# A change to a kernel

A Trainium2 kernel in Tile. Each change is traced through the code before it is run; then its result is given, and at the end why.

## The inputs

From the reference program:

~~~python
D_MODEL = 1024
BATCH = 1
SEQ = 256
DEPTH = 2
GRID_W = 64
CTX_LEN = 256
HEAD_DIM = 64
MIX_WIDTH = 1024
N_MOD = 9
FFN_HIDDEN = 2816
NORM_EPS = 1e-6
FOURIER_GROUPS = 4
FOURIER_WIDTH = FOURIER_GROUPS * HEAD_DIM
GLA_HEADS = 6
GLA_DK = 64
GLA_DV = 128
GLA_GATE_RANK = 16
GLA_TAU = 16.0
GLA_CHUNK = 64
CONV_GROUPS = 4
CONV_WIDTH = CONV_GROUPS * HEAD_DIM
CONV_TAPS = 3
DIFF_HEADS = 6
DIFF_DV = 2 * HEAD_DIM
Q_BLOCK = 128
ROPE_THETA = 10000.0
ROPE_AXIS_DIM = HEAD_DIM // 2
N_EVEN = (DEPTH + 1) // 2
N_ODD = DEPTH // 2
EVEN_SPLITS = (FOURIER_WIDTH, GLA_HEADS * GLA_DK, GLA_HEADS * GLA_DK, GLA_HEADS * GLA_DV, GLA_HEADS * GLA_DV, GLA_GATE_RANK, GLA_GATE_RANK)
EVEN_IN = sum(EVEN_SPLITS)
ODD_SPLITS = (CONV_WIDTH, CONV_WIDTH, CONV_WIDTH, DIFF_HEADS * 2 * HEAD_DIM, DIFF_HEADS * 2 * HEAD_DIM, DIFF_HEADS * DIFF_DV)
ODD_IN = sum(ODD_SPLITS)
N_MIXERS = 2
RET_QK_DIM = 256
RET_HEADS = D_MODEL // RET_QK_DIM
RET_V_DIM = 2 * RET_QK_DIM
RET_CHUNK = 128
def setup_inputs(seed=0):
    out = dict(first_inputs(seed))
    for name, value in second_inputs(seed + 1).items():
        if name != "x":
            out[name + "_2"] = value
    return out
def setup_inputs(seed=0):
    import zlib
    import numpy as np
    out = dict(_drawn_inputs(seed))
    spreads = {}
    factors = {'ada_b': 2.928,
     'norm_ffn1': 4.454,
     'norm_ffn2': 4.954,
     'gla_gate_b': 6.765,
     'gla_norm': 5.666,
     'conv_b': 187.438,
     'lambda_q1': 8.0,
     'lambda_k1': 8.0,
     'lambda_q2': 3.47,
     'diff_norm': 25.463,
     'rel_bias_2': 5.267}
    for name, (base, spread) in spreads.items():
        noise = np.random.default_rng([zlib.crc32(name.encode()), seed]).standard_normal(out[name].shape)
        drawn = base * np.exp(spread * noise) if base else spread * noise
        out[name] = jnp.asarray(drawn.astype(out[name].dtype))
    for name, factor in factors.items():
        out[name] = (out[name] * factor).astype(out[name].dtype)
    return out
~~~

## The kernel

This version passes the check below. Parts that the changes do not touch are left out, as marked.

~~~python
import math
from contextlib import ExitStack
import numpy as np
import concourse.bass as bass
import concourse.tile as tile
from concourse import mybir
from concourse.masks import make_identity
F32 = mybir.dt.float32
F32R = mybir.dt.float32r
BF16 = mybir.dt.bfloat16
I32 = mybir.dt.int32
AF = mybir.ActivationFunctionType
# ... lines 13 to 16 left out
P = 128
T = 256
T2 = 512
KD = 8
# ... lines 21 to 30 left out
def _build(ctx, tc, nc, A, out):
    ctx.enter_context(tc.manual_schedule())
    cp = ctx.enter_context(tc.tile_pool(name="cp", bufs=1))
    wp = ctx.enter_context(tc.tile_pool(name="wp", bufs=3))
    tp = ctx.enter_context(tc.tile_pool(name="tp", bufs=2))
# ... lines 36 to 38 left out
    V, S, G, PE = nc.vector, nc.scalar, nc.gpsimd, nc.tensor
    def pa(name):
        return psA.tile([P, T2], F32, tag="mm", name=name)
    def pb(name):
        return psB.tile([P, T2], F32, tag="sm", name=name)
    def act(out, in_, func=AF.Copy, **kw):
        S.activation(out=out, in_=in_, func=func, **kw)
    def tt(out, a, b, op):
        V.tensor_tensor(out=out, in0=a, in1=b, op=op)
    def gtt(out, a, b, op):
        G.tensor_tensor(out=out, in0=a, in1=b, op=op)
    def stt(out, a, s, b, op0, op1, **kw):
        V.scalar_tensor_tensor(out=out, in0=a, scalar=s, in1=b, op0=op0, op1=op1, **kw)
    def ts(out, a, s1, s2, op0, op1=None):
        if op1 is None:
            V.tensor_scalar(out=out, in0=a, scalar1=s1, scalar2=None, op0=op0)
        else:
            V.tensor_scalar(out=out, in0=a, scalar1=s1, scalar2=s2, op0=op0, op1=op1)
    K = {"clk": 0.0}
# ... lines 58 to 68 stand in the diff
                bg.remove(self)
# ... lines 70 to 75 stand in the diff
                j.step()
    def settle(jobs):
        jobs = [j for j in jobs if j.live]
        while jobs:
            for j in jobs:
                j.step()
            jobs = [j for j in jobs if j.live]
    def mm(out, lhsT, rhs, start=True, stop=True):
        PE.matmul(out, lhsT, rhs, start=start, stop=stop)
        n = out.shape[-1]
        K["clk"] += max(n, 256) / 2400.0 if lhsT.dtype == F32R else max(4 * n, 512) / 2400.0
# ... lines 87 to 90 left out
    def split(hi, lo, src):
        act(hi, src)
        tt(lo, src, hi.bitcast(F32), ALU.subtract)
# ... lines 94 to 98 left out
    zhi = cp.tile([P, KD, T2], F32R, name="zhi")
    zlo = cp.tile([P, KD, T2], F32R, name="zlo")
# ... lines 101 to 121 left out
    plan = []
    def plan_k(first, n):
        for i in range(n):
            plan.append((A["wk"][first + i], 2048))
    def plan_out(i, order):
        for d, hh in order:
            plan.append((A["wo"][i, d, hh], 1408))
    whole = [(d, hh) for d in range(KD) for hh in range(2)]
    def plan_ffn_halves(first, i):
        for hh in range(2):
# ... lines 132 to 137 stand in the diff
    plan_k(80, 12 + 4)
    plan_k(96, NF)
    plan_out(3, whole)
    plan_k(118, 24)
    for d in range(KD):
        plan.append((A["wr"][d], 2048))
# ... lines 144 to 148 left out
    RAW, SPL = 2, 3
    W = {"raw": {}, "spl": {}, "dma": 0, "split": 0, "use": 0, "freed": 0}
    def w_dma():
        i = W["dma"]
        ap, n = plan[i]
        t = wp.tile([P, 2048], F32, tag="raw", name=f"raw{i}", bufs=RAW)
        nc.sync.dma_start(out=t[:, 0:n], in_=ap)
        W["raw"][i] = t
        W["dma"] += 1
    def w_split():
        i = W["split"]
        n = plan[i][1]
        t = W["raw"].pop(i)
        hi = wp.tile([P, 2048], F32R, tag="whi", name=f"whi{i}", bufs=SPL)
        lo = wp.tile([P, 2048], F32R, tag="wlo", name=f"wlo{i}", bufs=SPL)
        split(hi[:, 0:n], lo[:, 0:n], t[:, 0:n])
        W["spl"][i] = (hi, lo)
        W["split"] += 1
    def pump():
        while W["dma"] < min(len(plan), W["split"] + RAW):
            w_dma()
        while W["split"] < min(len(plan), W["freed"] + SPL):
            w_split()
            while W["dma"] < min(len(plan), W["split"] + RAW):
                w_dma()
    class Chunk:
        def __init__(self, i, cols):
            hi, lo = W["spl"].pop(i)
# ... lines 177 to 179 left out
    def wget(cols=256, ahead=True):
        if ahead:
            pump()
        i = W["use"]
        if i >= W["split"]:
            pump()
        W["use"] += 1
        return Chunk(i, cols)
    def wfree():
        W["freed"] += 1
    mod = [cp.tile([P, 2, 72], F32, name=f"mod{l}") for l in range(2)]
    amul = cp.tile([P, 2, 3, 2, KD], F32, name="amul")
    ghalf = cp.tile([P, 2, 2, 2, KD], F32, name="ghalf")
    def mcol(l, c, s, j):
        return mod[l][:, c, s * 8 + j: s * 8 + j + 1]
    def acol(l, n, c, j):
        return amul[:, l, n, c, j:j + 1]
    units = [(l, s, j) for l in range(2) for s in range(2 if l == 0 else 0, 9) for j in range(8)]
    M = {"pos": 0, "fetched": 0}
    def cond(pool):
        cc = pool.tile([P, 2, 1024], F32, tag="cc", name="cc")
        src = A["cc"]
        nc.gpsimd.dma_start(out=cc, in_=bass.AP(tensor=src.tensor, offset=src.offset, ap=[[0, P], [1024, 2], [1, 1024]]))
        act(cc, cc, AF.Silu)
        M["cc"] = cc
    def mod_steps(pool, n, last):
        for _ in range(n):
            i = M["pos"]
            if i >= last:
                return
            while M["fetched"] < min(last, i + 3):
# ... lines 211 to 221 left out
                V.tensor_tensor_reduce(out=jk, in0=t, in1=M["cc"][:, c], scale=1.0, scalar=0.0,
                                       op0=ALU.mult, op1=ALU.add, accum_out=mcol(l, c, s, j))
# ... lines 224 to 234 left out
    SEG = {0: slice(0, T), 1: slice(T, T2)}
    ALL = slice(0, T2)
    LAT = slice(0, T)
    def rstd(srcs, scale, eps):
        n = len(srcs)
        st = pb("stat")
        for i, group in enumerate(srcs):
            for q, a in enumerate(group):
                mm(st[:, i:i + 1], a, ones[:, 0:1], q == 0, q == len(group) - 1)
        ms = tp.tile([P, 8], F32, tag="ms", name="ms")
        ts(ms[:, 0:n], st[:, 0:n], scale, eps, ALU.mult, ALU.add)
        r = tp.tile([P, 8], F32, tag="rs", name="rs")
        gtt(r[:, 0:n], ms[:, 0:n], mhalf[:, 0:n], ALU.pow)
        return r
    def bcast(r, n):
        rb = pb("rb")
# ... lines 251 to 256 stand in the diff
            self.acc = tp.tile([P, T2], F32, tag="acc", name="acc", bufs=1)
            self.last = tp.tile([P, T2], F32, tag="sq7", name="sq7", bufs=1)
            self.jobs = {}
            self.apply = apply or self.modulated
        def add(self, j, sl):
            n = sl.stop - sl.start
            if j == 0:
                act(self.acc[:, sl], h[:, j, sl], AF.Square)
            elif j < 7:
                q = tp.tile([P, T2], F32, tag="sq", name="sq")
                act(q[:, 0:n], h[:, j, sl], AF.Square)
                if j < 6:
                    gtt(self.acc[:, sl], self.acc[:, sl], q[:, 0:n], ALU.add)
                else:
                    tt(self.acc[:, sl], self.acc[:, sl], q[:, 0:n], ALU.add)
            else:
                act(self.last[:, sl], h[:, j, sl], AF.Square)
                for c in range(2):
                    if SEG[c].start >= sl.start and SEG[c].stop <= sl.stop:
                        self.jobs[c] = Job(self.chain(c), 1.4)
        def chain(self, c):
            o = c * T
            r = rstd([[self.acc[:, o + i * P:o + (i + 1) * P], self.last[:, o + i * P:o + (i + 1) * P]] for i in range(2)],
# ... lines 280 to 292 stand in the diff
    def feat(ps, w, t, sl, yhi=None, ylo=None, ks=range(KD), first=True, last=True):
        yhi, ylo = (zhi, zlo) if yhi is None else (yhi, ylo)
        ks = list(ks)
        for k in ks:
            mm3(ps[:, sl], w.hi[:, k, t * P:(t + 1) * P], w.lo[:, k, t * P:(t + 1) * P],
                yhi[:, k, sl], ylo[:, k, sl], first and k == ks[0], last and k == ks[-1])
            tick()
    def tok(ps, w, q):
        for k in range(KD):
            mm3(ps, zhi[:, k, q * P:(q + 1) * P], zlo[:, k, q * P:(q + 1) * P], w.hi[:, k], w.lo[:, k], k == 0, k == KD - 1)
            tick()
    def f_item(ps, w, t, sl):
        n = ps[:, sl]
        return lambda k: (n, (w.hi[:, k, t * P:(t + 1) * P], zhi[:, k, sl]), (w.lo[:, k, t * P:(t + 1) * P], zhi[:, k, sl]),
                          (w.hi[:, k, t * P:(t + 1) * P], zlo[:, k, sl]))
# ... lines 308 to 310 left out
    def kouter(items, k0=0, k1=KD):
# ... lines 312 to 328 left out
    def ffn512(l, which, norm, nxt, side, begin=None):
        pss = begin() if begin else None
        with tc.tile_pool(name="fp", bufs=2) as fp, tc.tile_pool(name="ap", bufs=1) as ap:
            for hh in range(2):
# ... lines 333 to 335 left out
                if hh == 0:
                    if pss is None:
                        ws = [wget(ahead=False), wget(ahead=False)]
                        pss = [(pa("pg"), pa("pu")) for _ in ws]
# ... lines 340 to 348 left out
                while f < HF:
                    w = wget()
                    pg, pu = pa("pg"), pa("pu")
# ... lines 352 to 357 left out
                def drain(ps, j, c):
                    stt(h[:, j, SEG[c]], ps[:, SEG[c]], ghalf[:, l, which, c, j:j + 1], h[:, j, SEG[c]], ALU.mult, ALU.add)
                for j in range(KD - 1 if hh else KD):
                    w = wget(P)
                    ps = pa("po")
                    feat(ps, w, 0, ALL, ghi, glo, range(HF))
                    wfree()
                    for c in range(2):
                        drain(ps, j, c)
                    if hh:
                        nxt.add(j, ALL)
# ... lines 369 to 376 stand in the diff
                    wfree()
    def ffn256(begin, drain):
        with tc.tile_pool(name="fp", bufs=2) as fp:
            ghi = fp.tile([P, NF, T], F32R, tag="ghi", name="ghi", bufs=1)
            glo = fp.tile([P, NF, T], F32R, tag="glo", name="glo", bufs=1)
            ws = [wget(ahead=False), wget(ahead=False)]
            pss = [(pa("pg"), pa("pu")) for _ in ws]
            begin()
            kouter([f_item(pss[i][t], ws[i], t, LAT) for i in range(2) for t in range(2)])
            for f in range(NF):
                if f >= 2:
                    w = wget()
                    pg, pu = pa("pg"), pa("pu")
                    feat(pg, w, 0, LAT)
                    feat(pu, w, 1, LAT)
                else:
                    pg, pu = pss[f]
                wfree()
                gate_tile(fp, pg, pu, ghi, glo, f, LAT)
            for j in range(KD):
                ps = pa("po")
                for hh in range(2):
                    w = wget(P)
                    feat(ps, w, 0, LAT, ghi[:, hh * HF:(hh + 1) * HF], glo[:, hh * HF:(hh + 1) * HF], range(HF), hh == 0, hh == 1)
                    wfree()
                drain(j, ps)
    def even_mixer(norm):
        ep = ectx.enter_context(tc.tile_pool(name="ep", bufs=1))
        Lt = ep.tile([P, GLA_H, T2], F32, tag="L", name="Lt")
        Mt = ep.tile([P, GLA_H, T2], F32, tag="M", name="Mt")
# ... lines 407 to 417 stand in the diff
        nc.gpsimd.dma_start(out=scm, in_=A["smask"])
        attm = [[ep.tile([P, 4, P], F32, tag=f"attm{c}{d}", name=f"attm{c}{d}") for d in range(2)] for c in range(2)]
        for c in range(2):
            for d in range(2):
# ... lines 422 to 436 stand in the diff
        for c in range(2):
            for q in range(2):
                act(vt[:, 2 * c + q, 0:T], pv[c][q][:, LAT])
        def gates():
            yield 0.5
            for hd in range(GLA_H):
                pl = pb("pl")
                mm(pl, gw[:, hd], zg)
# ... lines 445 to 447 left out
                yield 0.6
            for hd in range(GLA_H):
                act(Lt[:, hd], Lt[:, hd], AF.Ln, bias=1.0)
                tt(Mt[:, hd], Mt[:, hd], Lt[:, hd], ALU.subtract)
                V.tensor_tensor_scan(out=Lt[0:64, hd], data0=scm[0:64], data1=Mt[0:64, hd], initial=0.0, op0=ALU.mult, op1=ALU.add)
# ... lines 453 to 460 stand in the diff
            for e in range(2):
                hd = 2 * p + e
                eb = ep.tile([P, T2], F32, tag="eb", name="eb", bufs=2)
                enb = ep.tile([P, T2], F32, tag="enb", name="enb", bufs=2)
# ... lines 465 to 467 left out
                for d in range(2):
                    dst = slice(64 * d, 64 * d + 64)
                    stt(qd[dst, e], pq[src], 0.125, eb[dst], ALU.mult, ALU.mult)
                    tt(kd[dst, e], pk[src], enb[dst], ALU.mult)
# ... lines 472 to 477 left out
            jobs = [None, None]
            def unit(c):
                sl = SEG[c]
# ... lines 481 to 500 left out
                kwT = ep.tile([P, 4, P], F32, tag="kwT", name="kwT", bufs=2)
# ... lines 502 to 521 left out
                po = pb("o")
                for e in range(2):
                    hd = 2 * p + e
                    for q in range(2):
# ... lines 526 to 528 left out
                        mm(o, vl, attm[c][1][:, 2 * e + q], False, False)
                        for n in (2 * q, 2 * q + 1):
                            mm(po[:, e * T + n * 64:e * T + (n + 1) * 64], Sn[c][:, e, n],
                               qd[:, e, c * T + n * 64:c * T + (n + 1) * 64], False, n == 2 * q + 1)
                og = ep.tile([P, T2], F32, tag="og", name="og", bufs=1)
                act(og, po, AF.Copy, scale=gla_g)
                sq = ep.tile([P, T2], F32, tag="sqo", name="sqo", bufs=1)
                act(sq, po, AF.Square)
                yield 1.6
                r = rstd([[sq[:, i * P:(i + 1) * P]] for i in range(4)], 1.0 / 128, 1e-6)
# ... lines 539 to 544 stand in the diff
        job = None
        for p in range(3):
            if p > 0:
                wv = wget()
                for t2 in range(2):
                    ps = pa("pv")
                    for q in range(2):
# ... lines 552 to 568 stand in the diff
                ps = pa("zr")
                feat(ps, w, t, ALL)
                hd = 2 * i + t
                sz = ep.tile([P, T2], F32, tag="eb", name="sz", bufs=2)
                act(sz, ps, AF.Silu)
                if i == 2:
# ... lines 575 to 580 stand in the diff
        nc.gpsimd.dma_start(out=cs, in_=A["f_cs"])
        ct = ep.tile([P, 2, 2, T], F32, tag="kd", name="ct")
        nc.gpsimd.dma_start(out=ct, in_=A["f_ct"])
        for t in range(2):
            ps = pa("pf")
            feat(ps, w, t, ALL)
            act(zf[:, t], ps)
        wfree()
        for hd in range(GLA_H):
            split(zhi[:, 2 + hd], zlo[:, 2 + hd], Yt[:, hd])
# ... lines 591 to 603 left out
    def odd_mixer(norm):
# ... lines 605 to 619 left out
        def rope(ps, hi, lo):
            xs = op.tile([P, T], F32, tag="xs", name="xs")
            act(xs, ps)
            sw = op.tile([P, T], F32, tag="sw", name="sw")
            V.stream_shuffle(sw, xs, [(i + 16) % 32 for i in range(32)])
            t1 = op.tile([P, T], F32, tag="t1", name="t1")
            gtt(t1, xs, ropc[:, 0], ALU.mult)
            tt(sw, sw, ropc[:, 1], ALU.mult)
            tt(sw, sw, t1, ALU.add)
            split(hi, lo, sw)
        def attn(hd, khi, klo, qhi, qlo, i):
            for qt in range(2):
                pss = []
                sm = op.tile([P, 8], F32, tag="smx", name="smx", bufs=4)
                for s in range(2):
                    r = slice(64 * s, 64 * s + 64)
                    ps = pb("sc")
                    qs = slice(qt * P, (qt + 1) * P)
                    mm3(ps, qhi[r, i, qs], qlo[r, i, qs], khi[r, i], klo[r, i], True, True)
                    V.tensor_reduce(out=sm[:, s:s + 1], in_=ps, axis=AX.X, op=ALU.max)
                    pss.append(ps)
                ts(sm[:, 2:4], sm[:, 0:2], -0.125, None, ALU.mult)
                es = []
                for s in range(2):
# ... lines 644 to 655 stand in the diff
                aT = op.tile([P, 4, P], F32, tag="aT", name="aT")
                act(aT, pt)
                if qt == 0:
                    po = pb("oo")
                yield 1.0
                for kt in range(4):
                    mm(po[:, qt * P:(qt + 1) * P], vt[:, kt, hd * P:(hd + 1) * P], aT[:, kt], kt == 0, kt == 3)
            og = op.tile([P, T], F32, tag="og", name="og")
            act(og, po[:, LAT], AF.Copy, scale=dg)
# ... lines 665 to 669 left out
            rb = bcast(r, 2)
# ... lines 671 to 674 left out
        job = None
        for i in range(3):
# ... lines 677 to 681 left out
            if i == 0:
                pv = [[pa("pv"), pa("pv")], [pb("pv"), pb("pv")]]
                for c in range(2):
                    norm.finish(c)
                    kouter([f_item(pk[t], wk, t, SEG[c]) for t in range(2)] +
                           [t_item(pv[c][q][:, LAT], wv, 2 * c + q) for q in range(2)])
                for c in range(2):
                    for q in range(2):
                        act(vt[:, 2 * c + q, 0:T], pv[c][q][:, LAT])
                wfree()
                wfree()
            else:
# ... lines 694 to 699 stand in the diff
            if i > 0:
                for c in range(2):
                    ps = pa("pv")
                    for q in range(2):
# ... lines 704 to 717 stand in the diff
        yhi, ylo = zhi[:, :, T:T2], zlo[:, :, T:T2]
        zc = op.tile([P, 2, T], F32, tag="zc", name="zc", bufs=1)
        w = wget()
        for t in range(2):
            ps = pa("pc")
            feat(ps, w, t, LAT)
            act(zc[:, t], ps[:, LAT])
        wfree()
        u = op.tile([P, 2, T + 2], F32, tag="u", name="u", bufs=1)
        G.memset(u[:, :, 0:1], 0.0)
# ... lines 728 to 753 left out
    def retention(begin):
# ... lines 755 to 762 left out
        def rope(dst, a, b):
            c, s = rt[:, 0], rt[:, 1]
            t = rp.tile([P, 2, T], F32, tag="rtmp", name="rtmp")
            tt(dst[:, 0], a, c, ALU.mult)
            tt(t[:, 0], b, s, ALU.mult)
            tt(dst[:, 1], a, s, ALU.mult)
            tt(t[:, 1], b, c, ALU.mult)
            tt(dst[:, 0], dst[:, 0], t[:, 0], ALU.subtract)
            tt(dst[:, 1], dst[:, 1], t[:, 1], ALU.add)
        def head(hd, qr, kr, v, sg):
# ... lines 773 to 783 left out
            for b in range(2):
                py = pb("y")
                for e in range(2):
                    vs = slice((2 * b + e) * P, (2 * b + e + 1) * P)
# ... lines 788 to 796 left out
            rb = bcast(r, 2)
# ... lines 798 to 802 left out
        job = None
        for hd in range(4):
            qk = []
            ws = [wget(ahead=hd > 0), wget(ahead=hd > 0)]
            if hd == 0:
                pss = [[pa("pqk"), pa("pqk")] for _ in range(2)]
                begin()
                kouter([f_item(pss[i][t], ws[i], t, LAT) for i in range(2) for t in range(2)])
            for i in range(2):
                if hd > 0:
                    ps = pa("pqk")
                    for t in range(2):
                        feat(ps[:, t * T:(t + 1) * T], ws[i], t, LAT)
                wfree()
                d = rp.tile([P, 2, T], F32, tag=f"qr{i}", name=f"qr{i}")
                if hd > 0:
                    rope(d, ps[:, 0:T], ps[:, T:T2])
                else:
                    rope(d, pss[i][0][:, LAT], pss[i][1][:, LAT])
                qk.append(d)
            v = rp.tile([P, 2, T2], F32, tag="rv", name="rv")
# ... lines 824 to 834 stand in the diff
                ts(v[:, q], v[:, q], vs[:, q, 3:4], None, ALU.subtract)
            sg = rp.tile([P, 4, T], F32, tag="rsg", name="rsg")
            for i in range(2):
                w = wget()
                for t in range(2):
                    ps = pa("pj")
                    feat(ps, w, t, LAT)
                    act(sg[:, 2 * i + t], ps[:, LAT], AF.Silu)
                wfree()
            if job:
                job.finish()
            job = Job(head(hd, qk[0], qk[1], v, sg))
# ... lines 847 to 850 left out
    class LN:
        def __init__(self, X, i, pool, out=None):
            self.X, self.i, self.pool, self.out = X, i, pool, out
            self.acc = pool.tile([P, T], F32, tag="lacc", name="lacc")
# ... lines 855 to 857 left out
        def tile(self, j, ps):
            X = self.X
            stt(X[:, j], X[:, j], ALPHA, ps, ALU.mult, ALU.add)
            if j == 1:
                tt(self.acc, X[:, 0], X[:, 1], ALU.add)
            elif 1 < j < 7:
                tt(self.acc, self.acc, X[:, j], ALU.add)
            if j == 6:
                self.job = Job(self.center(), 1.2)
            if j == 7:
                self.job.finish()
                self.sub(7)
                self.job = Job(self.chain(), 0.0)
# ... lines 871 to 881 left out
        def sub(self, j):
            X = self.X
            tt(X[:, j], X[:, j], self.m[:, 0:T], ALU.subtract)
            act(self.sq[:, j], X[:, j], AF.Square)
        def chain(self):
            X, i, pool = self.X, self.i, self.pool
# ... lines 888 to 899 left out
            rb = pb("lrb")
# ... lines 901 to 917 left out
        def finish(self):
            self.job.finish()
    def bias_lines():
        with tc.tile_pool(name="bp", bufs=1) as bp:
# ... lines 922 to 935 left out
    def dilated(begin, lines):
# ... lines 937 to 948 left out
        def quad(n, q, k, v):
            for hq in range(4):
# ... lines 951 to 962 left out
                V.tensor_tensor_reduce(out=e[:, 0:3], in0=p0[:, 0:384].rearrange("p (g t) -> p g t", g=3),
                                       in1=bs[:, :, 0:P][:, :, ::-1], accum_out=sm[:, 0:1], **kw)
                V.tensor_tensor_reduce(out=e[:, 3:7].rearrange("p (g a) t -> p g (a t)", g=2), in0=p1[0].rearrange("p (g t) -> p g t", g=2),
                                       in1=bs[:, 0:2][:, :, ::-1], accum_out=sm[:, 1:2], **kw)
                V.tensor_tensor_reduce(out=e[:, 7:9].rearrange("p a t -> p (a t)"), in0=p1[1][:, 0:T],
                                       in1=bs[:, 2][:, ::-1], accum_out=sm[:, 2:3], **kw)
                tt(sm[:, 1:2], sm[:, 1:2], sm[:, 2:3], ALU.max)
# ... lines 970 to 981 stand in the diff
                    for i in range(n_):
                        PE.transpose(pt[:, i * P:(i + 1) * P], e[:, 4 * b + i], ident)
                    if b % 2 == 0:
# ... lines 985 to 991 stand in the diff
                for g in range(3):
                    vg = v[:, :, g, hq * 64:(hq + 1) * 64]
                    mm(o[:, 0:P], vg[:, 0], pT[:, g], g == 0, g == 2)
                for g in range(3):
                    vg = v[:, :, g, hq * 64:(hq + 1) * 64]
                    mm(o[:, P:T], vg[:, 0], pT[:, 3 + 2 * g], g == 0, False)
                    mm(o[:, P:T], vg[:, 1], pT[:, 4 + 2 * g], False, g == 2)
                if hq % 2 == 1:
                    split(yhi[:, 2 * n + tl], ylo[:, 2 * n + tl], po[:, LAT])
                yield 0.2
        job = None
        for n in range(4):
# ... lines 1004 to 1006 left out
            for g in range(3):
                ws = [wget(ahead=n + g > 0), wget(ahead=n + g > 0)]
                if n + g == 0:
                    pss = [[pa("pqk"), pa("pqk")] for _ in range(2)]
                    begin()
                    kouter([f_item(pss[i][t], ws[i], t, LAT) for i in range(2) for t in range(2)])
                for i, dst in enumerate((q, k)):
                    if n + g > 0:
                        ps = pa("pqk")
                        for t in range(2):
                            feat(ps[:, t * T:(t + 1) * T], ws[i], t, LAT)
                        act(dst[:, g], ps.rearrange("p (a t) -> p a t", a=2), AF.Copy, scale=0.125 if i == 0 else 1.0)
                    else:
# ... lines 1020 to 1025 stand in the diff
                    tok(ps[:, t * T:(t + 1) * T], w, t)
                wfree()
                act(v[:, :, g], ps.rearrange("p (a t) -> p a t", a=2))
            if job:
                job.finish()
            job = Job(quad(n, q, k, v), 0.8)
        return yhi, ylo, job
    def start(norm):
        with tc.tile_pool(name="sp", bufs=1) as sp:
# ... lines 1035 to 1038 left out
            def fetch(j):
                t = sp.tile([P, KD, T], F32, tag="ad0", name=f"ad{j}", bufs=3)
                nc.sync.dma_start(out=t, in_=A["ada0"][j])
                ads.append(t)
            def gather(j):
                pm = pb("pm")
                V.memset(pm[:, 0:T], 0.0)
                for k in range(KD):
                    g = 32 * (k % 4)
                    mm(pm[g:g + 2, 0:T], cT[:, k], ads[j][:, k], k < 4, k >= 4)
                sb = sp.tile([P, T], F32, tag="pms", name="pms", bufs=2)
                act(sb, pm[:, 0:T])
                return pm, sb
            def spread(j, pm, sb):
                for i in range(2):
                    mm(pm[:, T + 2 * i:T + 2 * i + 2], sb[:, i * P:(i + 1) * P], sel)
                ts(mod[0][:, :, j], pm[:, T:T + 2], modb[:, 0, j:j + 1], None, ALU.add)
                ts(amul[:, 0, 0, :, j], pm[:, T + 2:T + 4], b1[:, j:j + 1], gains[:, 0, j:j + 1], ALU.add, ALU.mult)
            fetch(0)
            w_dma()
            fetch(1)
            w_dma()
            fetch(2)
            for j in range(KD):
                norm.add(j, ALL)
            for job in list(norm.jobs.values()):
                bg.remove(job)
            srcs = [[norm.acc[:, i * P:(i + 1) * P], norm.last[:, i * P:(i + 1) * P]] for i in range(4)]
            r = rstd(srcs, 1.0 / 1024, 1e-6)
            g0 = gather(0)
            rb = bcast(r, 4)
            rs = sp.tile([P, T2], F32, tag="rsb", name="rsb")
            act(rs, rb)
            ws = [wget(), wget(), wget()]
            pss = [(pa("pg"), pa("pu")), (pa("pg"), pa("pu")), (pb("pg"), pb("pu"))]
            items = [f_item(pss[i][t], ws[i], t, ALL) for i in range(3) for t in range(2)]
            spread(0, *g0)
            for j in range(KD):
                for c in range(2):
                    norm.modulated(c, j, rs[:, SEG[c]])
                if j + 1 < KD:
                    g0 = gather(j + 1)
                    if j + 3 < KD:
                        fetch(j + 3)
                for it in items:
                    ps, a, b, d = it(j)
                    mm(ps, *a, j == 0, False)
                    mm(ps, *b, False, False)
                    mm(ps, *d, False, j == KD - 1)
                if j + 1 < KD:
                    spread(j + 1, *g0)
        return pss
    norm = RMS(0, 0, SH1)
    nxt = RMS(0, 1, SHM)
    ffn512(0, 0, norm, nxt, lambda pool, n: mod_steps(pool, n, 56), begin=lambda: start(norm))
    norm = nxt
    ectx = ExitStack()
    even_mixer(norm)
    norm = RMS(0, 2, SH2)
    def mixed(ps, j, c):
        stt(h[:, j, SEG[c]], ps[:, SEG[c]], mcol(0, c, GM, j), h[:, j, SEG[c]], ALU.mult, ALU.add)
# ... lines 1100 to 1115 stand in the diff
        wfree()
    ectx.close()
    nxt = RMS(1, 0, SH1)
    ffn512(0, 1, norm, nxt, lambda pool, n: mod_steps(pool, n, 112))
    norm, nxt = nxt, RMS(1, 1, SHM)
    ffn512(1, 0, norm, nxt, lambda pool, n: mod_steps(pool, n, 128))
    norm = nxt
    ectx = ExitStack()
    yhi, ylo, tail = odd_mixer(norm)
    norm = RMS(1, 2, SH2)
    ws = [wget(), wget()]
    pss = [pa("po") for _ in range(4)]
# ... lines 1128 to 1131 left out
    for i in range(4):
        w = ws[i] if i < 2 else wget()
        for t in range(2):
            j = 2 * i + t
            ps = pss[j] if i < 2 else pa("po")
            feat(ps, w, t, LAT, yhi, ylo, range(6 if i < 2 else 0, KD), i >= 2, True)
            stt(h[:, j, LAT], ps[:, LAT], mcol(1, 0, GM, j), h[:, j, LAT], ALU.mult, ALU.add)
            norm.add(j, LAT)
        wfree()
    ectx.close()
# ... lines 1142 to 1148 stand in the diff
        nxt.add(j, LAT)
    ffn256(lambda norm=norm: norm.finish(0), drain1)
    norm = nxt
    lp = ctx.enter_context(tc.tile_pool(name="lp", bufs=1))
    lines = bias_lines()
    ectx = ExitStack()
    yh, job = retention(lambda norm=norm: norm.finish(0))
    ln = LN(X, 0, lp)
    ws = [wget(P), wget(P)]
    pss = [pa("po"), pa("po")]
# ... lines 1159 to 1168 left out
        ps = pss[j] if j < 2 else pa("po")
# ... lines 1170 to 1176 left out
    yhi, ylo, job = dilated(ln2.finish, lines)
    ln = LN(X, 2, lp)
    ws = [wget(), wget()]
    pss = [pa("po") for _ in range(4)]
# ... lines 1181 to 1271 left out
def _pack(inp):
    a = {k: np.asarray(v) for k, v in inp.items()}
    A = {}
# ... lines 1275 to 1284 left out
    A["lngb"] = fm(ln.reshape(8, 1024))
    gb = a["gla_gate_b"][0].reshape(2, GLA_H, 64).transpose(0, 2, 1).reshape(P, GLA_H)
    cw = a["conv_w"][0].reshape(3, 2, P).transpose(2, 1, 0).reshape(P, 6)
    cb = a["conv_b"][0].reshape(2, P).T
    A["smallc"] = np.concatenate([a["gla_norm"].reshape(P, 1), a["diff_norm"].reshape(P, 1), cw, cb, gb], 1)
    A["lamv"] = np.stack([a["lambda_q1"][0], a["lambda_q2"][0], a["lambda_k1"][0], a["lambda_k2"][0]], 1)
    ev = a["even_w_in"][0]
    zf, zq, zk, zv, zr, zgf, zgb = np.split(ev, np.cumsum([256, 384, 384, 768, 768, 16]), axis=1)
    vqk = np.concatenate([zv.reshape(1024, 3, 256), zq.reshape(1024, 3, P), zk.reshape(1024, 3, P)], 2).reshape(1024, -1)
    ev = np.concatenate([vqk, zr, zf], 1)
# ... lines 1295 to 1301 stand in the diff
    A["gw"] = gw.reshape(48, GLA_H, P)
    od = a["odd_w_in"][0]
    zb, zc, zx, oq, ok, ov = np.split(od, np.cumsum([256, 256, 256, 768, 768]), axis=1)
    kvq = np.concatenate([w.reshape(1024, 3, 256) for w in (ok, ov, oq)], 2).reshape(1024, -1)
    od = np.concatenate([kvq, zc, zx, zb], 1)
    rw = a["ret_w_in_2"][0]
    rq, rk, rv, rg = np.split(rw, [1024, 2048, 4096], axis=1)
    eo = lambda w: w.reshape(1024, 4, 128, 2).transpose(0, 1, 3, 2).reshape(1024, 4, 256)
    rw = np.concatenate([eo(rq), eo(rk), rv.reshape(1024, 4, 512), rg.reshape(1024, 4, 512)], 2).reshape(1024, -1)
    at = a["attn_w_in_2"][0].reshape(1024, 3, 3, 4, 256).transpose(0, 3, 2, 1, 4).reshape(1024, -1)
# ... lines 1312 to 1327 left out
    A = {k: nc.dram_tensor(k + "_dram", v.shape, F32, kind="ExternalInput").ap() for k, v in arrays.items()}
# ... lines 1329 to 1334 left out
~~~

## The check

Each version is built for the chip and then run in the instruction-level simulator with its race detector on. The run must end, and the outputs must be finite and agree with the reference within bounds. A version can fail by a data race, a semaphore race, a deadlock, NaN or inf, wrong values, a read of memory that it has not written, or a refusal by the build. The simulator fills memory that was never written with NaN and refuses most reads of bytes that still belong to an earlier tile. Tile gives a tile its slot at its first write; tiles of one tag take their slots in the order in which the code first writes them, while other ready work may be reordered; a deadlock over slots is found when the kernel is built.

## Change 1, to the kernel above

~~~diff
--- before.py
+++ after.py
@@ -58,11 +58,14 @@
     bg = []
     class Job:
         def __init__(self, gen, delay=0.0):
-            self.gen, self.wake, self.live = gen, K["clk"] + delay, True
+            self.gen, self.wake, self.live, self.passed = gen, K["clk"] + delay, True, set()
             bg.append(self)
         def step(self):
             try:
                 d = next(self.gen)
+                if isinstance(d, str):
+                    self.passed.add(d)
+                    d = 0.0
                 self.wake = K["clk"] + (d or 0.0)
             except StopIteration:
                 self.live = False
@@ -70,6 +73,12 @@
         def finish(self):
             while self.live:
                 self.step()
+        def until(self, mark):
+            while self.live and mark not in self.passed:
+                if gates_job and gates_job[0].live:
+                    gates_job[0].step()
+                self.step()
+    gates_job = []
     def tick():
         for j in list(bg):
             while j.live and j.wake <= K["clk"]:
@@ -132,6 +141,7 @@
             plan_k(first + HF * hh, HF)
             plan_out(i, [(d, hh) for d in range(KD)])
     plan_ffn_halves(0, 0)
+    plan.append((A["wg"], 384))
     plan_k(22, 10 + 4)
     plan_ffn_halves(36, 1)
     plan_ffn_halves(58, 2)
@@ -251,6 +261,14 @@
         for i in range(n):
             mm(rb[:, P * i:P * (i + 1)], r[:, i:i + 1].to_broadcast([P, P]), ident)
         return rb
+    def stages(gens):
+        prev = None
+        for g in gens:
+            next(g)
+            if prev is not None:
+                next(prev, None)
+            prev = g
+        next(prev, None)
     class RMS:
         def __init__(self, l, n, sh, apply=None):
             self.l, self.n, self.sh = l, n, sh
@@ -280,13 +298,13 @@
                      1.0 / 1024, 1e-6)
             yield 1.7
             rb = bcast(r, 2)
-            for j in range(KD):
-                self.apply(c, j, rb)
+            stages(self.apply(c, j, rb) for j in range(KD))
         def modulated(self, c, j, rb):
             sl = SEG[c]
             t = tp.tile([P, T], F32, tag="pt", name="pt", bufs=3)
             stt(t, h[:, j, sl], acol(self.l, self.n, c, j), rb[:, 0:T], ALU.mult, ALU.mult)
             act(zhi[:, j, sl], t, AF.Identity, bias=mcol(self.l, c, self.sh, j))
+            yield
             stt(zlo[:, j, sl], t, mcol(self.l, c, self.sh, j), zhi[:, j, sl].bitcast(F32), ALU.add, ALU.subtract)
         def finish(self, c):
             self.jobs[c].finish()
@@ -369,8 +387,8 @@
                     side(ap, 1 if hh else 2)
                 if hh:
                     w = wget(P)
-                    ps = pa("po")
                     for c in range(2):
+                        ps = pa("po")
                         feat(ps, w, 0, SEG[c], ghi, glo, range(HF))
                         drain(ps, 7, c)
                         nxt.add(7, SEG[c])
@@ -407,11 +425,6 @@
         vt = ep.tile([P, 4, 768], F32, tag="v", name="vt")
         gw = ep.tile([48, GLA_H, P], F32, tag="S", name="gw", bufs=2)
         nc.gpsimd.dma_start(out=gw, in_=A["gw"])
-        wgr = ep.tile([P, KD, 48], F32, tag="og", name="wgr")
-        nc.gpsimd.dma_start(out=wgr, in_=A["wg"])
-        wgh = ep.tile([P, KD, 48], F32R, tag="kwT", name="wgh", bufs=2)
-        wgl = ep.tile([P, KD, 48], F32R, tag="kwT", name="wgl", bufs=2)
-        split(wgh, wgl, wgr)
         msk = ep.tile([P, 2, P], F32, tag="msk", name="msk")
         nc.gpsimd.dma_start(out=msk, in_=A["gmask"])
         scm = ep.tile([P, T2], F32, tag="kw", name="scm")
@@ -422,15 +435,17 @@
                 G.memset(attm[c][d], 0.0)
         zg = ep.tile([48, T2], F32, tag="sqo", name="zg")
         pz = pb("pz")
+        wg = wget(48, ahead=False)
         wv = wget(ahead=False)
-        wq = wget(ahead=False)
         pv = [[pa("pv") for _ in range(2)] for _ in range(2)]
         def g_item(sl):
-            return lambda k: (pz[0:48, sl], (wgh[:, k], zhi[:, k, sl]), (wgl[:, k], zhi[:, k, sl]), (wgh[:, k], zlo[:, k, sl]))
+            return lambda k: (pz[0:48, sl], (wg.hi[:, k], zhi[:, k, sl]), (wg.lo[:, k], zhi[:, k, sl]), (wg.hi[:, k], zlo[:, k, sl]))
         for c in range(2):
             norm.finish(c)
             kouter([g_item(SEG[c])] + [t_item(pv[c][q][:, LAT], wv, 2 * c + q) for q in range(2)])
         wfree()
+        wfree()
+        pump()
         act(zg, pz[0:48])
         def vcopy(i, t2, ps):
             act(vt[:, 2 * t2:2 * t2 + 2, i * T:(i + 1) * T], ps.rearrange("p (a b) -> p a b", a=2))
@@ -453,8 +468,11 @@
                 V.tensor_tensor_scan(out=Lt[64:P, hd, ::-1], data0=scm[64:P, ::-1], data1=Mt[64:P, hd, ::-1], initial=0.0, op0=ALU.mult, op1=ALU.add)
                 yield 0.6
         gj = Job(gates())
+        gates_job.append(gj)
         Yt = Mt
         def pair(p, pq, pk):
+            while gj.live:
+                yield 0.3
             qd = ep.tile([P, 2, T2], F32, tag="qd", name="qd")
             kd = ep.tile([P, 2, T2], F32, tag="kd", name="kd")
             ebl = ep.tile([P, 2, KD], F32, tag="ebl", name="ebl", bufs=2)
@@ -539,6 +557,7 @@
                 yield 2.2
                 rb = bcast(r, 4)
                 tt(Yt[:, 2 * p:2 * p + 2, sl], og.rearrange("p (e t) -> p e t", e=2), rb.rearrange("p (e t) -> p e t", e=2), ALU.mult)
+            yield "scaled"
             yield 5.0
             yield from unit(1)
             yield from unit(0)
@@ -552,17 +571,17 @@
                         tok(ps[:, q * T:(q + 1) * T], wv, 2 * t2 + q)
                     vcopy(p, t2, ps)
                 wfree()
-                wq = wget()
+                pump()
+                job.until("scaled")
+            wq = wget()
             pq, pk = pa("pq"), pa("pk")
             feat(pq, wq, 0, ALL)
             feat(pk, wq, 1, ALL)
             wfree()
-            if p == 0:
-                gj.finish()
-            else:
+            pump()
+            if job:
                 job.finish()
             job = Job(pair(p, pq, pk))
-            tick()
         for i in range(3):
             w = wget()
             for t in range(2):
@@ -575,6 +594,7 @@
                     job.finish()
                 tt(Yt[:, hd], Yt[:, hd], sz, ALU.mult)
             wfree()
+            pump()
         w = wget()
         zf = ep.tile([P, 2, T2], F32, tag="qd", name="zf")
         cs = ep.tile([P, T], F32, tag="og", name="cs")
@@ -644,12 +664,12 @@
                     e = op.tile([P, T2], F32, tag=f"e{s}", name=f"e{s}")
                     act(e, pss[s], AF.Exp, scale=0.125, bias=sm[:, 2 + s:3 + s], accum_out=sm[:, 4 + s:5 + s])
                     es.append(e)
-                yield 3.2
+                yield 4.5
                 V.reciprocal(sm[:, 6:8], sm[:, 4:6])
                 tt(sm[:, 7:8], sm[:, 7:8], nlam, ALU.mult)
                 ts(es[1], es[1], sm[:, 7:8], None, ALU.mult)
                 stt(es[0], es[0], sm[:, 6:7], es[1], ALU.mult, ALU.add)
-                yield 1.8
+                yield 2.6
                 pt = pb("aT")
                 for kt in range(4):
                     PE.transpose(pt[:, kt * P:(kt + 1) * P], es[0][:, kt * P:(kt + 1) * P], ident)
@@ -694,6 +714,7 @@
                 for t in range(2):
                     feat(pk[t], wk, t, ALL)
                 wfree()
+                pump()
             for t in range(2):
                 split(khi[:, t, T:T2], klo[:, t, T:T2], pk[t][:, T:T2])
                 rope(pk[t][:, 0:T], khi[:, t, 0:T], klo[:, t, 0:T])
@@ -704,14 +725,17 @@
                         tok(ps[:, q * T:(q + 1) * T], wv, 2 * c + q)
                     act(vt[:, 2 * c:2 * c + 2, i * T:(i + 1) * T], ps.rearrange("p (a b) -> p a b", a=2))
                 wfree()
+                pump()
             wq = wget()
             qhi = op.tile([P, 2, T], F32R, tag="qhi", name="qhi")
             qlo = op.tile([P, 2, T], F32R, tag="qlo", name="qlo")
-            pq = pa("pq")
+            pq = [pa("pq"), pa("pq")]
             for t in range(2):
-                feat(pq[:, t * T:(t + 1) * T], wq, t, LAT)
-                rope(pq[:, t * T:(t + 1) * T], qhi[:, t], qlo[:, t])
+                feat(pq[t], wq, t, LAT)
             wfree()
+            pump()
+            for t in range(2):
+                rope(pq[t][:, LAT], qhi[:, t], qlo[:, t])
             if job:
                 job.finish()
             job = Job(pairs(i, khi, klo, qhi, qlo), 3.0)
@@ -824,11 +848,12 @@
             vs = rp.tile([P, 2, 4], F32, tag="vs", name="vs")
             for i in range(2):
                 w = wget()
-                ps = pa("pv")
                 for q in range(2):
-                    tok(ps[:, q * T:(q + 1) * T], w, q)
-                    act(v[:, q, i * T:(i + 1) * T], ps[:, q * T:(q + 1) * T], AF.Copy, accum_out=vs[:, q, i:i + 1])
+                    ps = pa("pv")
+                    tok(ps[:, LAT], w, q)
+                    act(v[:, q, i * T:(i + 1) * T], ps[:, LAT], AF.Copy, accum_out=vs[:, q, i:i + 1])
                 wfree()
+                pump()
             tt(vs[:, :, 2], vs[:, :, 0], vs[:, :, 1], ALU.add)
             ts(vs[:, :, 3], vs[:, :, 2], 1.0 / 512, None, ALU.mult)
             for q in range(2):
@@ -970,12 +995,12 @@
                 ts(sm[:, 4:6], sm[:, 0:2], -1.0, None, ALU.mult)
                 act(e[:, 0:3], e[:, 0:3], AF.Exp, bias=sm[:, 4:5], accum_out=sm[:, 6:7])
                 act(e[:, 3:9], e[:, 3:9], AF.Exp, bias=sm[:, 5:6], accum_out=sm[:, 7:8])
-                yield 3.6
+                yield 6.0
                 V.reciprocal(sm[:, 8:10], sm[:, 6:8])
                 ts(e[:, 0:3], e[:, 0:3], sm[:, 8:9], None, ALU.mult)
                 ts(e[:, 3:9], e[:, 3:9], sm[:, 9:10], None, ALU.mult)
                 pT = ap.tile([P, 9, P], F32, tag="pT", name="pT")
-                yield 1.5
+                yield 3.0
                 for b in range(3):
                     n_ = 4 if b < 2 else 1
                     pt = pb("pT")
@@ -985,7 +1010,7 @@
                         act(pT[:, 4 * b:4 * b + n_], pt[:, 0:n_ * P])
                     else:
                         V.tensor_copy(pT[:, 4:8], pt)
-                yield 1.3
+                yield 2.0
                 if hq % 2 == 0:
                     po = pb("po")
                 o = po[r]
@@ -1020,6 +1045,8 @@
                         for t in range(2):
                             act(dst[:, g, t], pss[i][t][:, LAT], AF.Copy, scale=0.125 if i == 0 else 1.0)
                     wfree()
+                    if n + g > 0:
+                        pump()
                 w = wget()
                 ps = pa("pv")
                 for t in range(2):
@@ -1100,16 +1127,17 @@
     for i in range(4):
         w = wget()
         for t in range(2):
-            ps = pa("po")
             j = 2 * i + t
             ks = [2, 3, 4, 5, 6, 7, 0, 1]
             if j < 7:
+                ps = pa("po")
                 feat(ps, w, t, ALL, ks=ks)
                 for c in range(2):
                     mixed(ps, j, c)
                 norm.add(j, ALL)
             else:
                 for c in range(2):
+                    ps = pa("po")
                     feat(ps, w, t, SEG[c], ks=ks)
                     mixed(ps, j, c)
                     norm.add(j, SEG[c])
@@ -1142,7 +1170,9 @@
     X = h[:, :, LAT]
     def final(c, j, rb):
         stt(X[:, j], X[:, j], gains[:, 6, j:j + 1], rb[:, 0:T], ALU.mult, ALU.mult)
-        split(zhi[:, j, LAT], zlo[:, j, LAT], X[:, j])
+        act(zhi[:, j, LAT], X[:, j])
+        yield
+        tt(zlo[:, j, LAT], X[:, j], zhi[:, j, LAT].bitcast(F32), ALU.subtract)
     nxt = RMS(0, 0, 0, final)
     def drain1(j, ps):
         stt(h[:, j, LAT], ps[:, LAT], ghalf[:, 1, 1, 0, j:j + 1], h[:, j, LAT], ALU.mult, ALU.add)
@@ -1295,7 +1325,7 @@
     wg = np.zeros((1024, 48), np.float32)
     wg[:, 0:16] = zgf
     wg[:, 32:48] = zgb
-    A["wg"] = wg.reshape(KD, P, 48).transpose(1, 0, 2)
+    A["wg"] = wg.reshape(KD, P, 48).transpose(1, 0, 2).reshape(P, 384)
     gw = np.zeros((48, GLA_H, 2, 64), np.float32)
     gw[0:16, :, 0] = a["gla_gate_w"][0, 0].reshape(16, GLA_H, 64)
     gw[32:48, :, 1] = a["gla_gate_w"][0, 1].reshape(16, GLA_H, 64)
~~~

### Trace

Step 1. The hunks in order.
- Job: adds `passed`, turns a yielded string into a mark, adds `until` and the list `gates_job`. Python only.
- plan: inserts `(A["wg"], 384)` after the first FFN's chunks, so later weight indices rise by one.
- `stages`: a helper that advances generators one behind another.
- RMS: `chain` calls `stages(self.apply(c, j, rb) for j in range(KD))`, and `modulated` gains a `yield` between the write of `zhi` and the write of `zlo`.
- ffn512: the last tile takes one PSUM tile `po` (tag "mm") per segment.
- even_mixer: removes `wgr`, `wgh`, `wgl` (tags "og", "kwT"); `wg` comes from the weight stream; `wq` is fetched later; `pump()` is added.
- pair: waits on `gj.live` and marks "scaled"; the main loop drops `gj.finish()` and `tick()` and gains `until`.
- odd_mixer: longer delays, extra pumps, `pq` as two tiles.
- retention: one "mm" tile per `q`, and a pump.
- dilated: longer delays, and a pump.
- even output: `po` per segment at j = 7.
- `final`: becomes a generator.
- `_pack`: `wg` flattened to [P, 384].

Step 2. Job marks. Can `finish` spin for ever on `while gj.live: yield 0.3`? At p=0 `job` is None, so nothing is finished. At p=1 `job.until("scaled")` runs first and steps `gates_job[0]` on each trip until it ends, after which the pair proceeds past its wait. When `job.finish()` follows, the gates are dead. In `tick`, a 0.3 delay puts `wake` above `K["clk"]`, so that loop ends too. A string gives d = 0.0 and the next `next` returns 5.0. The line `gates_job[0].step()` removes the spin.

Step 3. Weight stream. The order of use in the mixer is `wget(48, ahead=False)` and then `wv`, which matches the insertion before `plan_k(22, ...)`. The vqk packing alternates a 256-wide v with q and k, so wv, wq, wv, wq follows. At most two chunks are outstanding against SPL = 3, and `pump` stops at `W["freed"] + SPL`. Both `wfree()` calls come after the two `kouter` trips, so every reader of wg and wv is issued before a split can reuse the slot. The view with cols = 48 is made in the left-out body of `Chunk` (lines 177 to 179), so how 384 columns are cut is not visible. `_pack` gives [P, 8·48] = 384, which agrees with the plan entry.

Step 4. PSUM tag "mm" in the even mixer. `pv` at p=0 takes four tiles live at once, so the pool holds at least four. At p=1 the old pq and pk plus two pv make four, and `until("scaled")` issues the reads of pq and pk before the next pair is written. At p=2's tail, without `tick()`, the pair first runs inside `feat` for `zr`: pq, pk and zr make three. The `sz` tile of tag "eb" is written after that `feat`, hence after the pair's eb tiles. No cycle appears here.

Step 5. Tags that lost tiles. "og" now begins with the unit's `og`, "kwT" with `kwT`, and neither has a reader of the removed tiles: `g_item` now uses `wg.hi` and `wg.lo`. `zg` is still written by `act(zg, pz[0:48])` before `gj` is made.

Step 6. The generator conversion. In `stages`, trip j=0 runs `next(g)`, which does the `stt` into t and the `act` into `zhi[:, 0]`. Trip j=1 runs its own first half, then `next(prev, None)` does the `zlo` write of j=0. The trip j=7 is closed by the final `next(prev, None)`. Two `pt` tiles are live against bufs=3. This path is complete, and `final` follows the same protocol through `apply`.

Step 7. Does every caller of `modulated` drive the generator? `chain` does. The other printed caller is in `start`:
`norm.modulated(c, j, rs[:, SEG[c]])`.
No hunk touches this line. Because the body of `modulated` now contains `yield`, the call only builds a generator object, which is then discarded; neither its `stt`, nor its `act`, nor its second `stt` is emitted. By hand: at j=0, c=0 and c=1 emit nothing, so `zhi[:, 0, :]` and `zlo[:, 0, :]` stay untouched. At j=3 and at j=7 the same holds, sixteen calls in all, with no instruction.

Step 8. What reads those bytes? In the same loop `it(j)` returns `zhi[:, k, sl]` and `zlo[:, k, sl]` as moving operands, and `mm(ps, *a, j == 0, False)` issues the matmul. Six items per j, three matmuls each, read all of `zhi[:, j, ALL]` and `zlo[:, j, ALL]`. `zhi` and `zlo` are allocated in `cp`, and this is the first FFN of the kernel: `ffn512(0, 0, norm, nxt, ..., begin=lambda: start(norm))`. Could an earlier chain have filled them? `start` removes the norm's jobs with `bg.remove(job)` and never finishes them, so `chain` is not run for this norm. The next norm's chain is created only after `nxt.add(7, ...)` at the FFN's end. Lines 101 to 121 are left out, but nothing printed writes these tiles before the matmuls, and the text of the passing version fills them exactly at this call. So the first matmul reads bytes never written.

Step 9. Remaining hunks. In ffn512 and the even output, a fresh `po` per segment is drained by its own `drain` or `mixed` before the next tile's work, so the count stays at two. In odd_mixer, `wfree()` follows both `feat` calls on `wq`, and `pq[t][:, LAT]` is the range written. In retention, `ps[:, LAT]` is written by `tok` and read by the following `act`, width 256 each. The pump in dilated comes after the chunk's matmuls. The altered yields only move the places in the traced order at which the jobs' next steps are issued. None of these shows a fault.

Step 10. Weighing. The discarded generator in `start` is certain on every schedule and is met in the first block, ahead of every other changed place. The matmuls on `zhi` and `zlo` consume memory nobody wrote. NaN reaching an output would be a consequence; the forecast is that the unwritten read is reported first. A lesser possibility is that the builder itself objects to a tile read before its first write, as a refusal or a slot cycle.

Verdict before the run: it reads memory that it has not written, or goes out of bounds (chance of passing: 2 in 100).

### Result

The version read memory that it had not written, or went out of bounds.

~~~text
RuntimeError: Attempt to read data for sbuf tensor zhi_75 (id: 7) accessed memory that's uninitialized
~~~

## Trying a fix

Step 7 found this fault: the untouched call `norm.modulated(c, j, rs[:, SEG[c]])` in `start` discards a generator. The tensor `zhi_75` of the message is the tile `zhi`, read by the matmuls of step 8. A repair must drive both halves there; `chain` already does.

~~~diff
--- before.py
+++ after.py
@@ -1102,6 +1102,5 @@
             spread(0, *g0)
             for j in range(KD):
-                for c in range(2):
-                    norm.modulated(c, j, rs[:, SEG[c]])
+                stages(norm.modulated(c, j, rs[:, SEG[c]]) for c in range(2))
                 if j + 1 < KD:
                     g0 = gather(j + 1)
~~~

`stages` exhausts both segments' generators before the items of that j are issued, so `zhi` and `zlo` are written ahead of every matmul that reads them. Two `pt` tiles are live against bufs=3. The build had already ended without a slot deadlock, though without these instructions. A second fault in the later blocks, such as the gate weights or the job marks, could still have been hidden by the early stop; it seems unlikely. Chance of passing: 88 in 100.

The patched version passed the check.

The run confirms that driving both halves in `start` ends the unwritten read, and no second fault appeared. The patch cures the fault and gives up no part of the change; the only order it alters is that the second segment's writes of `t` and `zhi` are issued before the first segment's `zlo` write. The other hunks passed only together, so none is proven alone, and the patched version was not run on a chip.

## Why change 1 failed

By Python's rule, seen in the code, calling a function whose body holds a `yield` builds a generator and runs none of that body. Before the change `modulated` had no `yield`, so the same call emitted its writes at once, ahead of the matmuls of that j.

A chip would be harmed too: the code gives it no instruction that computes these operands, so the first FFN would multiply leftover SBUF bytes (not run).

The trace in hindsight. Steps 7 and 8 decided it. Step 3 left the view inside `Chunk` open, and step 8 rested partly on the left-out lines 101 to 121; the message settles step 8, since the tile was indeed unwritten. The closing doubt in step 10, a refusal by the builder or a slot cycle, is settled too: the program was built and the simulator stopped at the read. The finished build also shows that the job loops of step 2 end and that the pumps and PSUM counts of steps 3, 4 and 9 gave that program no slot deadlock. The failing run says nothing about values, races or unwritten reads at those places, which lie later in the kernel. The patched version leaves those lines as the change wrote them, and it passed with all of them together, the view of `wg` included.

To carry over. When a change adds `yield` to a helper that emits instructions, check every call of it, including direct ones outside the adapted driver, for something that advances the generator past its last instruction.
